# A change to a kernel

A Trainium2 kernel in Tile. Each change is traced through the code before it is run; then its result is given, and at the end why.

## The inputs

From the reference program:

~~~python
D_MODEL = 1024
BATCH = 1
SEQ = 512
DEPTH = 1
CHUNK = 64
Q_BLOCK = 128
EPS = 1e-6
DN_HEADS = 8
DN_DK = 128
DN_DV = 128
DN_CONV = 4
MLA_HEADS = 8
MLA_NOPE = 128
MLA_ROPE = 64
MLA_DV = 128
MLA_KV_RANK = 256
ROPE_THETA = 10000.0
D_FF = 2816
FFN_CONV = 3
DN_QK = DN_HEADS * DN_DK
DN_V = DN_HEADS * DN_DV
MLA_QD = MLA_HEADS * (MLA_NOPE + MLA_ROPE)
MLA_VD = MLA_HEADS * MLA_DV
IN_SPLITS = (DN_QK, DN_QK, DN_V, DN_V, DN_HEADS, DN_HEADS, MLA_QD, MLA_KV_RANK, MLA_ROPE, D_MODEL, D_MODEL)
D_IN = DN_QK * 2 + DN_V * 2 + DN_HEADS * 2 + MLA_QD + MLA_KV_RANK + MLA_ROPE + 2 * D_MODEL
PLE_DIM = 256
BRANCH_WIDTH = D_MODEL // 2
N_BRANCH = 4
SG_BLOCK = 128
SG_GROUPS = 4
SG_WIDTH = BRANCH_WIDTH
GLA_HEADS = 4
GLA_DK = 64
GLA_DV = BRANCH_WIDTH // GLA_HEADS
GLA_RANK = 16
GLA_TAU = 16.0
ATT_HEADS = 8
ATT_HD = BRANCH_WIDTH // ATT_HEADS
ATT_BAND = 9
MAX_REL = 256
REL_TABLE = CHUNK + MAX_REL
CONV_WIDTH = BRANCH_WIDTH
CONV_K = 31
D_FF_2 = 4 * D_MODEL
def setup_inputs(seed=0):
    out = dict(first_inputs(seed))
    for name, value in second_inputs(seed + 1).items():
        if name != "x":
            out[name + "_2"] = value
    return out
def setup_inputs(seed=0):
    import zlib
    import numpy as np
    out = dict(_drawn_inputs(seed))
    spreads = {}
    factors = {'norm1_w': 8.0,
     'dn_norm_w': 8.0,
     'mla_kv_norm_w': 8.0,
     'mla_w_uk': 3.143,
     'mla_q_norm_w': 8.0,
     'mla_k_norm_w': 8.0,
     'norm2_w': 7.398,
     'ffn_conv_b': 26.603,
     'sg_ln_g_2': 35.832,
     'sg_ln_b_2': 64.0,
     'gla_b_a_2': 16.563,
     'gla_norm_g_2': 31.984,
     'conv_dw_b_2': 70.896,
     'conv_ln_g_2': 200.0,
     'conv_ln_b_2': 200.0,
     'b_gate_2': 51.735,
     'norm3_g_2': 200.0,
     'b_ple_gate_2': 200.0,
     'norm1_g_2': 5.079,
     'sg_b_2': 25.296,
     'gla_w_a2_2': 4.927,
     'att_rel_bias_2': 31.533,
     'norm2_g_2': 8.0,
     'p_2': 8.0,
     'w_ple_gate_2': 8.0,
     'w_ple_2': 8.0}
    for name, (base, spread) in spreads.items():
        noise = np.random.default_rng([zlib.crc32(name.encode()), seed]).standard_normal(out[name].shape)
        drawn = base * np.exp(spread * noise) if base else spread * noise
        out[name] = __import__('jax').numpy.asarray(drawn.astype(out[name].dtype))
    for name, factor in factors.items():
        out[name] = (out[name] * factor).astype(out[name].dtype)
    return out
~~~

## The kernel

This version passes the check below. Parts that the changes do not touch are left out, as marked.

~~~python
from contextlib import ExitStack
import numpy as np
import concourse.bass as bass
import concourse.tile as tile
from concourse import mybir
F32 = mybir.dt.float32
F32R = mybir.dt.float32r
I32 = mybir.dt.int32
AF = mybir.ActivationFunctionType
ALU = mybir.AluOpType
AX = mybir.AxisListType
P = 128
T = 512
D = 1024
KD = 8
EPS = 1e-6
# ... lines 17 to 24 left out
VO = {}
# ... lines 26 to 48 left out
DNAMES = {_n for _n, _ in DCONSTS}
# ... lines 50 to 52 left out
def constants():
    out = np.zeros((P, NCST), np.float32)
    outd = np.zeros((P, NDCST), np.float32)
    def put(name, a):
        o, n = CO[name]
        (outd if name in DNAMES else out)[:, o:o + n] = a
# ... lines 59 to 61 left out
    put("ident", np.eye(P))
    put("ones", 1.0)
    put("bdones", half[:, None] == half[None, :])
    put("onesA", (half == 0)[:, None] * np.ones((1, P)))
    put("onesB", (half == 1)[:, None] * np.ones((1, P)))
    tri = (j % 64)[:, None] <= i64[None, :]
    put("tri", tri)
    put("trin", np.where(tri, 0.0, NEG))
    put("trit", (half[:, None] == half[None, :]) & (j[:, None] <= j[None, :]))
    sel = np.zeros((P, 16))
    for h in range(2):
        for kind in range(2):
            for p in range(4):
                sel[64 + kind * 8 + 2 * p + h, h * 8 + kind * 4 + p] = 1.0
    put("sel", sel)
    put("eye16", np.eye(16).reshape(1, 256))
    put("inv", (10000.0 ** (-np.arange(32, dtype=np.float64) / 32)).astype(np.float32)[j % 32][:, None])
# ... lines 79 to 83 left out
    put("cst", cst)
    put("sgn", np.where((j % 64) < 32, -1.0, 1.0)[:, None])
# ... lines 86 to 91 left out
def layout(i):
# ... lines 93 to 121 left out
    a["vecs"] = np.ascontiguousarray(np.concatenate([parts[n] for n, _ in VECS], axis=1))
# ... lines 123 to 125 left out
    a["crow"] = np.ascontiguousarray(i["c"][0].reshape(1, D))
    w = i["w_in"][0]
    o = np.cumsum([0, 1024, 1024, 1024, 1024, 8, 8, 1536, 256, 64, 1024, 1024])
    q3 = w[:, o[6]:o[7]].reshape(D, 8, 192)
    a["w_dn"] = wtiles(w[:, :4096])
    a["w_misc"] = np.ascontiguousarray(
        np.concatenate([w[:, o[8]:o[9]], w[:, o[4]:o[6]]], axis=1).reshape(KD, P, 80).transpose(1, 0, 2))
    a["w_qn"] = wtiles(q3[:, :, :128].reshape(D, 1024))
    a["w_qr"] = wtiles(q3[:, :, 128:].reshape(D, 512))
    a["w_ckv"] = wtiles(w[:, o[7]:o[8]])
    a["w_gdn"] = wtiles(w[:, o[9]:o[10]])
    a["w_gml"] = wtiles(w[:, o[10]:o[11]])
    a["w_uk"] = wtiles(i["mla_w_uk"][0])
    a["w_uv"] = np.ascontiguousarray(i["mla_w_uv"][0].reshape(2, P, 4, 256).transpose(2, 1, 0, 3))
    for n in ("w_out_dn", "w_out_mla", "w_o"):
        a[n] = wtiles(i[n][0])
    a["ffn_up"] = wtiles(i["ffn_w_up"][0])
    a["ffn_down"] = wtiles(i["ffn_w_down"][0])
    w = i["w_in_2"][0]
    o = np.cumsum([0, 512, 512, 256, 256, 512, 512, 16, 512, 512, 512, 512, 512])
    def tok(m):
        return np.ascontiguousarray(m.reshape(KD, P, 2, 256).transpose(2, 1, 0, 3))
    for n, k in (("w_su", 0), ("w_gq", 2), ("w_gk", 3), ("w_gr", 5), ("w_aq", 7), ("w_ak", 8), ("w_ca", 10),
                 ("w_cg", 11)):
        a[n] = wtiles(w[:, o[k]:o[k + 1]])
    for n, k in (("w_sv", 1), ("w_gv", 4), ("w_av", 9)):
        a[n] = tok(w[:, o[k]:o[k + 1]])
    a["w_ga"] = np.ascontiguousarray(w[:, o[6]:o[7]].reshape(KD, P, 16).transpose(1, 0, 2))
    a["w_a2"] = np.ascontiguousarray(i["gla_w_a2_2"][0])
    a["sg_g"] = np.ascontiguousarray(i["sg_ln_g_2"])
    a["sg_bb"] = np.ascontiguousarray(i["sg_ln_b_2"])
    a["sg_w"] = np.ascontiguousarray(i["sg_w_2"][0].transpose(2, 0, 1))
    a["sg_b"] = np.ascontiguousarray(i["sg_b_2"][0].reshape(1, 512))
    r = i["att_rel_bias_2"][0]
    a["relp"] = np.ascontiguousarray(np.pad(r, ((0, 0), (64, 256)), mode="edge")[:, ::-1])
    a["w_br"] = np.stack([wtiles(i["w_branch_2"][0, n]) for n in range(4)])
    a["w_ga4"] = np.stack([wtiles(i["w_gate_2"][0, n]) for n in range(4)])
    a["w_out2"] = wtiles(i["w_out_2"][0])
    a["w_ff1"] = wtiles(i["w_ff1_2"][0])
    a["w_ff2"] = wtiles(i["w_ff2_2"][0])
    a["w_pg"] = wtiles(i["w_ple_gate_2"][0])
    a["w_ple"] = wtiles(i["w_ple_2"][0])
    return a
def merge(*lists):
    items = []
    for pri, l in enumerate(lists):
        lo, hi, l = l if isinstance(l, tuple) else (0.0, 0.9 if pri == 0 else 1.0, l)
        for i, f in enumerate(l):
            items.append((lo + (hi - lo) * (i + 0.5) / len(l), pri, i, f))
# ... lines 175 to 180 stand in the diff
def _body(ctx, tc, A):
    nc = tc.nc
    PS = bass.MemoryType.PSUM
    def pool(name, bufs=1, space=None, side="left"):
        if space is None:
            return tc.tile_pool(name=name, bufs=bufs, side=side, reuse_waits="tile")
        return tc.tile_pool(name=name, bufs=bufs, space=space, reuse_waits="tile")
    const = ctx.enter_context(pool("const"))
    CS = const.tile([P, NCST], F32, name="CS")
    VS = const.tile([P, NV], F32, name="VS")
    mod = const.tile([P, 48], F32, name="mod")
    s1 = const.tile([P, KD], F32, name="s1")
    s2 = const.tile([P, KD], F32, name="s2")
    krraw = const.tile([64, T], F32, name="krraw")
    CH = 1024
    DC = [None]
    SP = [None]
    def C(name, i=0, n=None):
        o, m = CO[name]
        t = DC[0] if name in DNAMES else CS
        return t[:, o + i:o + (m if n is None else i + n)]
    def V(name, i=0, n=1):
        o, _ = VO[name]
        return VS[:, o + i:o + i + n]
    eps = C("cst", 0, 1)
    table = [None]
    before, group = [], []
    def after(i, others):
        for o in others:
            tc.add_manual_dep(i.ins, o.ins.name,
                              mybir.DependencyInfo(mybir.DependencyClass.NoSync, mybir.DependencyReason.DATA),
                              reason="table set order")
    def actf(func, **kw):
        if func not in (AF.Ln, AF.Exp):
            i = nc.scalar.activation(func=func, **kw)
            after(i, group)
            before.append(i)
            table[0] = None
            return i
        if table[0] is None:
            table[0] = tc.keep_in_program_order(nc.scalar.preload_act_table_set("natural_log_exp_and_others"))
            after(table[0], before)
            before.clear()
            group.clear()
        i = nc.scalar.activation(func=func, **kw)
        after(i, [table[0]])
        group.append(i)
        return i
    def acts(func, **kw):
        i = nc.scalar.activation(func=func, **kw)
        before.append(i)
        table[0] = None
        return i
    def rsqrt(pl, src, n, scale, bias):
# ... lines 235 to 237 left out
        nc.vector.tensor_scalar(out=a, in0=src, scalar1=scale, scalar2=bias, op0=ALU.mult, op1=ALU.add)
# ... lines 239 to 241 left out
        for _ in range(3):
# ... lines 243 to 246 left out
    def split_by(src, s, hi, lo):
        nc.scalar.activation(out=hi, in_=src, func=AF.Copy, scale=s)
        nc.vector.scalar_tensor_tensor(out=lo, in0=src, scalar=s, in1=hi.bitcast(F32), op0=ALU.mult, op1=ALU.subtract)
    def split(src, hi, lo):
        nc.scalar.activation(out=hi, in_=src, func=AF.Copy)
        nc.vector.tensor_tensor(out=lo, in0=src, in1=hi.bitcast(F32), op=ALU.subtract)
    def wload(src, kt, n):
        sp = SP[0]
        raw = sp.tile([P, CH], F32, tag="raw", name="raw", bufs=2)
        hi = sp.tile([P, CH], F32R, tag="hi", name="hi")
        lo = sp.tile([P, CH], F32R, tag="lo", name="lo")
        m = kt * n
        nc.sync.dma_start(out=raw[:, :m].rearrange("p (k c) -> p k c", k=kt), in_=src)
        split(raw[:, :m], hi[:, :m], lo[:, :m])
        return (hi[:, :m].rearrange("p (k c) -> p k c", k=kt), lo[:, :m].rearrange("p (k c) -> p k c", k=kt))
    def mm3(ps, wh, wl, xh, xl, start, stop):
        nc.tensor.matmul(ps, wh, xh, start=start, stop=False)
        nc.tensor.matmul(ps, wh, xl, start=False, stop=False)
        nc.tensor.matmul(ps, wl, xh, start=False, stop=stop)
    PSM = [None]
    def proj(w, xs, kt=KD, m=P, k0=0, ps=None, start=True, stop=True):
        xh, xl = xs
        wh, wl = w if isinstance(w, tuple) else wload(w, kt, m)
        if ps is None:
            ps = PSM[0].tile([P, T], F32, tag="mm", name="mm")
        o = ps if m == P else ps[:m]
        for k in range(kt):
            mm3(o, wh[:, k], wl[:, k], xh[:, k0 + k], xl[:, k0 + k],
                start and k == 0, stop and k == kt - 1)
        return ps
    def ada_steps(pl):
# ... lines 278 to 280 left out
        def one(j):
            if j % 4 == 0:
                st["am"] = pl.tile([P, 4, 2], F32, tag="am", name="am", bufs=2)
            for jj in (j, j + 1):
                for q in range(2):
                    raw = pl.tile([P, T], F32, tag="adraw", name="adraw", bufs=2)
                    qs = slice(q * T, q * T + T)
                    nc.sync.dma_start(out=raw, in_=A["w_adaT"][8 + jj][:, qs])
                    nc.vector.tensor_tensor_reduce(out=raw, in0=raw, in1=cb[:, qs], scale=1.0, scalar=0.0,
                                                   op0=ALU.mult, op1=ALU.add, accum_out=st["am"][:, jj % 4, q:q + 1])
            if j % 4 == 2:
                o = mod[:, 14 + j:18 + j]
                nc.vector.tensor_tensor(out=o, in0=st["am"][:, :, 0], in1=st["am"][:, :, 1], op=ALU.add)
                nc.vector.tensor_tensor(out=o, in0=o, in1=V("b_ada", 14 + j, 4), op=ALU.add)
        st = {}
        return [lambda j=j: one(j) for j in range(0, 32, 2)]
    def rms_rstd(pl, pst, src, kt, n, eps_ap):
        ps = pst.tile([P, T], F32, tag="st", name="stps")
        acc = None
        for k in range(kt):
            sq = pl.tile([P, T], F32, tag="sq", name="sq", bufs=2)
            nc.scalar.activation(out=sq, in_=src(k), func=AF.Square)
# ... lines 303 to 320 left out
    H2t = hp_.tile([P, 2, KD, T], F32R, name="H")
    H = (H2t[:, 0], H2t[:, 1])
    rctx = ExitStack()
    oap = rctx.enter_context(pool("oap", 1, side="right"))
    kqp = rctx.enter_context(pool("kqp", 3, side="right"))
    PRE = {}
    with pool("st0", 4, PS) as pst, pool("w0", 1) as w0:
# ... lines 328 to 338 left out
        def rows(j, m):
            raw = w0.tile([P, 2, D], F32, tag="ad", name="ad2", bufs=6)
# ... lines 341 to 345 left out
        def cols_(c0, m):
            ps = pst.tile([P, T], F32, tag="st", name="adrow")
            for q in range(2):
                raw = w0.tile([P, 4, T], F32, tag="ad", name="ad4", bufs=6)
# ... lines 350 to 355 left out
            pc = pst.tile([P, T], F32, tag="st", name="adcol")
# ... lines 357 to 359 left out
        def modulate(k0, k1):
            nc.vector.scalar_tensor_tensor(out=s1[:, k0:k1], in0=mod[:, 8 + k0:8 + k1], scalar=1.0,
                                           in1=V("norm1_w", k0, k1 - k0), op0=ALU.add, op1=ALU.mult)
            for k in range(k0, k1):
                nc.scalar.activation(out=X0[:, k], in_=X0[:, k], func=AF.Identity, scale=s1[:, k:k + 1],
                                     bias=mod[:, k:k + 1])
                split(X0[:, k], H[0][:, k], H[1][:, k])
        ss = pst.tile([P, T], F32, tag="st", name="ssx")
# ... lines 368 to 381 left out
        PRE[8] = wload(A["w_dn"][8], KD, P)
        PRE["misc"] = wload(A["w_misc"], KD, 80)
# ... lines 384 to 388 left out
    dA = dctx.enter_context(pool("dA"))
    dB = dctx.enter_context(pool("dB"))
    dpx = ExitStack()
    pst = dpx.enter_context(pool("pst", 1, PS))
    ppre = dpx.enter_context(pool("ppre", 1, PS))
# ... lines 394 to 399 left out
        return dB.tile([P, 8, 4], F32, name=name)
    beta, G, gc, egc, kds = small("beta"), small("G"), small("gc"), small("egc"), small("kds")
    eglA, eglB = small("eglA"), small("eglB")
    al, t1, t2 = small("al"), small("t1"), small("t2")
    ea = dB.tile([P, 4], F32, name="ea")
    bc4 = [P, 8, 4]
    mab = dA.tile([80, T], F32, tag="cacc", name="mab", bufs=2)
    def misc():
        mps = proj(PRE.pop("misc"), H, m=80)
        nc.scalar.activation(out=krraw, in_=mps[0:64], func=AF.Copy)
        nc.scalar.activation(out=mab[64:80], in_=mps[64:80], func=AF.Copy)
    def ab():
        aps = ppre.tile([P, T], F32, tag="pre", name="aps")
        selap = C("sel")
        for c in range(8):
            for h in range(2):
                nc.tensor.matmul(aps[64 * h:64 * h + 64, c * 8:c * 8 + 8], mab[64:80, c * 64:c * 64 + 64],
                                 selap[64:80, h * 8:h * 8 + 8], start=True, stop=True)
        apv = aps[:, 0:64].rearrange("p (c e) -> p c e", e=8)
        acts(func=AF.Tanh, out=beta, in_=apv[:, :, 4:8], scale=0.5)
        nc.vector.tensor_scalar(out=beta, in0=beta, scalar1=0.5, scalar2=0.5, op0=ALU.mult, op1=ALU.add)
        nc.vector.tensor_tensor(out=al, in0=apv[:, :, 0:4], in1=V("dn_dt", 0, 4).unsqueeze(1).to_broadcast(bc4),
                                op=ALU.add)
        actf(AF.Exp, out=ea, in_=V("dn_alog", 0, 4))
        nc.scalar.activation(out=t1, in_=al, func=AF.Abs)
        actf(AF.Exp, out=t1, in_=t1, scale=-1.0)
        actf(AF.Ln, out=t1, in_=t1, bias=C("cst", 1, 1))
        nc.vector.tensor_scalar(out=t2, in0=al, scalar1=0.0, scalar2=None, op0=ALU.max)
        nc.vector.tensor_tensor(out=t2, in0=t2, in1=t1, op=ALU.add)
        nc.vector.scalar_tensor_tensor(out=G, in0=t2, scalar=-1.0, in1=ea.unsqueeze(1).to_broadcast(bc4),
                                       op0=ALU.mult, op1=ALU.mult)
    def decay():
        gps = ppre.tile([P, T], F32, tag="pre", name="gps")
        Gf = G.rearrange("p c e -> p (c e)")
        for n, lh in enumerate(("trit", "bdones", "onesA", "onesB")):
            nc.tensor.matmul(gps[:, n * 32:n * 32 + 32], C(lh), Gf, start=True, stop=True)
        def gv(n):
            return gps[:, n * 32:n * 32 + 32].rearrange("p (c e) -> p c e", e=4)
        nc.vector.tensor_copy(out=gc, in_=gv(0))
        actf(AF.Exp, out=egc, in_=gc)
        nc.vector.tensor_tensor(out=t1, in0=gv(1), in1=gc, op=ALU.subtract)
        actf(AF.Exp, out=kds, in_=t1)
        actf(AF.Exp, out=eglA, in_=gv(2))
        actf(AF.Exp, out=eglB, in_=gv(3))
    tri_b = C("tri").unsqueeze(1).to_broadcast([P, 8, 64])
    trin_b = C("trin").unsqueeze(1).to_broadcast([P, 8, 64])
    ATT = [dB.tile([P, 4, P], F32, name=f"att{n}") for n in range(4)]
    for t in ATT:
        nc.gpsimd.memset(t, 0.0)
    Cl16 = dA.tile([P, 4, P], F32, name="Cl16")
    Cl32 = dA.tile([P, 4, P], F32, name="Cl32")
    nc.gpsimd.memset(Cl16, 0.0)
# ... lines 452 to 459 stand in the diff
            nc.vector.scalar_tensor_tensor(out=acc[:, s:], in0=ps[:, :T - s], scalar=V("dn_conv", widx * 4 + 3 - s),
                                           in1=acc[:, s:], op0=ALU.mult, op1=ALU.add)
# ... lines 462 to 487 stand in the diff
            ssp = pst.tile([P, T], F32, tag="st", name="ssp")
            for s in range(4):
                kind, h = divmod(s, 2)
                sq = dA.tile([P, 8, 64], F32, tag="dsq", name="dsq", bufs=2)
                nc.scalar.activation(out=sq, in_=st["KQ"][:, :, s], func=AF.Square)
                for c in range(8):
                    nc.tensor.matmul(ssp[64 * h:64 * h + 64, kind * 8 + c:kind * 8 + c + 1], sq[:, c],
                                     C("ones", 0, 1), start=True, stop=True)
            a, r = rsqrt(dB, ssp[:, 0:16], 16, 1.0, EPS)
            rq = dB.tile([P, 8], F32, tag="rq", name="rq", bufs=2)
            egq = dB.tile([P, 8], F32, tag="egq", name="egq", bufs=2)
            rki = dB.tile([P, 8], F32, tag="rki", name="rki")
            bp = dB.tile([P, 8], F32, tag="bp", name="bp")
            kdp = dB.tile([P, 8], F32, tag="kdp", name="kdp")
            nc.vector.tensor_tensor(out=bp, in0=r[:, 0:8], in1=r[:, 0:8], op=ALU.mult)
            nc.vector.tensor_tensor(out=bp, in0=bp, in1=beta[:, :, p], op=ALU.mult)
            nc.vector.tensor_tensor(out=st["E"], in0=st["E"], in1=bp.unsqueeze(2).to_broadcast(bc), op=ALU.mult)
            nc.vector.tensor_tensor(out=kdp, in0=bp, in1=kds[:, :, p], op=ALU.mult)
            nc.vector.tensor_tensor(out=rki, in0=a[:, 0:8], in1=r[:, 0:8], op=ALU.mult)
            nc.vector.tensor_scalar(out=rq, in0=r[:, 8:16], scalar1=float(128.0 ** -0.5), scalar2=None, op0=ALU.mult)
            nc.vector.tensor_tensor(out=egq, in0=rq, in1=egc[:, :, p], op=ALU.mult)
            st["rq"], st["egq"], st["rki"], st["kdp"] = rq, egq, rki, kdp
        def estep():
            GT = dA.tile([P, 8, 64], F32, tag="dsq", name="GT", bufs=2)
            nc.vector.tensor_tensor(out=GT, in0=tri_b, in1=G[:, :, p].unsqueeze(2).to_broadcast(bc), op=ALU.mult)
            gb = pst.tile([P, T], F32, tag="st", name="gb")
            nc.tensor.matmul(gb, C("bdones"), GT.rearrange("p c t -> p (c t)"), start=True, stop=True)
            E = dA.tile([P, 8, 64], F32, tag="E", name="E")
            nc.vector.tensor_tensor(out=E, in0=gb.rearrange("p (c t) -> p c t", t=64),
                                    in1=gc[:, :, p].unsqueeze(2).to_broadcast(bc), op=ALU.subtract)
            nc.vector.tensor_tensor(out=E, in0=E, in1=trin_b, op=ALU.add)
            acts(func=AF.Exp, out=E, in_=E)
            st["E"] = E
            st["C"] = dA.tile([P, 8, 64], F32, tag="C", name="C")
            st["kd"], st["ut"], st["wt"], st["U"], st["X"], st["kp"], st["vt"] = [], [], [], [], [], [], []
        def kkstep(b):
            KQ, E, Cc = st["KQ"], st["E"], st["C"]
            kk = ppre.tile([P, 4, P], F32, tag="pre", name="kk")
            for c4 in range(4):
                c = 4 * b + c4
                for h in range(2):
                    nc.tensor.matmul(kk[64 * h:64 * h + 64, c4].rearrange("p (a t) -> p a t", a=2),
                                     KQ[:, c, h], KQ[:, c, h::2], start=True, stop=True)
            cs = slice(4 * b, 4 * b + 4)
            at = ATT[(2 * p + b) % 4]
            nc.vector.tensor_tensor(out=Cc[:, cs], in0=kk[:, :, 0:64], in1=E[:, cs], op=ALU.mult)
            for h in range(2):
                r0 = 64 * h
                nc.vector.tensor_tensor(out=at[r0:r0 + 64, :, r0:r0 + 64], in0=kk[r0:r0 + 64, :, 64:128],
# ... lines 537 to 544 left out
        def tk(b):
            tp = ppre.tile([P, 4, P], F32, tag="pre", name="tpk")
            for c4 in range(4):
                nc.tensor.transpose(tp[:, c4], st["KQ"][:, 4 * b + c4, 0:2].rearrange("p h t -> p (h t)"), C("ident"))
            kp = dA.tile([P, 4, P], F32, tag="kp", name="kp", bufs=2)
# ... lines 550 to 554 left out
            st["kp"].append(kp)
            st["kd"].append(kd)
        def tv(b):
            tp = ppre.tile([P, 4, P], F32, tag="pre", name="tpv")
            for c4 in range(4):
                nc.tensor.transpose(tp[:, c4], st["vf"][:, 4 * b + c4].rearrange("p h t -> p (h t)"), C("ident"))
# ... lines 561 to 563 left out
            st["vt"].append(vt)
        def load_bk():
            st["BK"] = dA.tile([64, 16, 16], F32, tag="BK", name="BK")
            st["UK"] = dA.tile([64, 16, 16], F32, tag="UK", name="UK")
            nc.sync.dma_start(out=st["BK"], in_=A["scr"][p][0])
            nc.vector.tensor_copy(out=st["UK"].rearrange("p a b -> p (a b)"), in_=C("eye16")[0:64])
        def subst(ks):
            BK, UK = st["BK"], st["UK"]
            for k in ks:
                w = 16 - k
                TK = dA.tile([64, 256], F32, tag="TK", name="TK")
                tk = TK[:, :k * w].rearrange("p (a b) -> p a b", a=k)
                nc.vector.tensor_tensor(out=tk, in0=BK[:, 0:k, k:k + 1].to_broadcast([64, k, w]),
                                        in1=UK[:, k:k + 1, k:16].to_broadcast([64, k, w]), op=ALU.mult)
                nc.vector.tensor_tensor(out=UK[:, 0:k, k:16], in0=UK[:, 0:k, k:16], in1=tk, op=ALU.subtract)
        def wback():
# ... lines 580 to 585 left out
            for b in range(2):
                U = dB.tile([P, 4, P], F32, tag="U", name="U", bufs=3)
                Xb = dA.tile([P, 4, P], F32, tag="Xb", name="Xb", bufs=2)
# ... lines 589 to 595 left out
                                          in_=scr[1, q0:q0 + 4].rearrange("c j i -> j c i"))
                        nc.sync.dma_start(out=Xb[r0:r0 + 16, :, r0:r0 + 16],
                                          in_=scr[2, q0:q0 + 4].rearrange("c j i -> j c i"))
                st["U"].append(U)
                st["X"].append(Xb)
        def bdmm(lh, rh):
            pp = ppre.tile([P, 4, P], F32, tag="pre", name="pp")
            for c4 in range(4):
                nc.tensor.matmul(pp[:, c4], lh[:, c4], rh[:, c4], start=True, stop=True)
            return pp
        def lvl_steps(b):
            cs = slice(4 * b, 4 * b + 4)
            t = {}
            def s0():
                Cc = st["C"]
                for g in range(4):
                    r0 = 32 * g
                    i0 = (r0 % 64) + 16
                    nc.scalar.activation(out=Cl16[r0:r0 + 16, :, r0 + 16:r0 + 32], in_=Cc[r0:r0 + 16, cs, i0:i0 + 16],
                                         func=AF.Copy)
                for h in range(2):
                    r0 = 64 * h
                    nc.scalar.activation(out=Cl32[r0:r0 + 32, :, r0 + 32:r0 + 64], in_=Cc[r0:r0 + 32, cs, 32:64],
                                         func=AF.Copy)
                t["P"] = dA.tile([P, 4, P], F32, tag="Pb", name="Pb")
                pp = bdmm(Cl16, st["X"][b])
                nc.scalar.activation(out=t["P"], in_=pp, func=AF.Copy)
            def s1():
                Xb = st["X"][b]
                pp = bdmm(st["U"][b], t["P"])
                nc.vector.tensor_tensor(out=Xb, in0=Xb, in1=pp, op=ALU.subtract)
            def s2():
                U = st["U"][b]
                pp = bdmm(t["P"], U)
                nc.vector.tensor_tensor(out=U, in0=U, in1=pp, op=ALU.subtract)
            def s3():
                t["P"] = dA.tile([P, 4, P], F32, tag="Pb", name="Pb2")
                pp = bdmm(Cl32, st["X"][b])
                nc.scalar.activation(out=t["P"], in_=pp, func=AF.Copy)
            def s5():
                pp = bdmm(st["U"][b], st["vt"][b])
                ut = dB.tile([P, 4, P], F32, tag="ut", name="ut", bufs=3)
                nc.scalar.activation(out=ut, in_=pp, func=AF.Copy)
                st["ut"].append(ut)
            def s6():
                pp = bdmm(st["kp"][b], st["U"][b])
                wt = dB.tile([P, 4, P], F32, tag="wt", name="wt", bufs=3)
                nc.scalar.activation(out=wt, in_=pp, func=AF.Copy)
                st["wt"].append(wt)
            return [s0, s1, s2, s3, s2, s5, s6]
        def gap():
            pass
        early = ([estep, sums] + [lambda b=b: kkstep(b) for b in range(2)] + [load_bk]
                 + [lambda f=f, b=b: f(b) for b in range(2) for f in (tk, tv)]
                 + [lambda ks=ks: subst(ks) for ks in (range(15, 11, -1), range(11, 8, -1), range(8, 4, -1), range(4, 0, -1))]
                 + [wback])
        return early, lvl_steps(0), lvl_steps(1)
    def chain_steps(p):
        st = ST[p]
        def state(c):
            b, c4 = divmod(c, 4)
            if c == 0:
                st["o"] = dB.tile([P, 8, P], F32, tag="o", name="o")
                st["ss"] = dB.tile([P, 8], F32, tag="os", name="os", bufs=2)
                st["vn"] = st["ut"][0][:, 0]
                return
            S = st["S"]
            pw = pch.tile([P, P], F32, tag="c1", name="pw")
            for h in range(2):
                nc.tensor.matmul(pw[64 * h:64 * h + 64], st["wt"][b][:, c4, 64 * h:64 * h + 64], S[:, h],
                                 start=True, stop=True)
            vn = dB.tile([P, P], F32, tag="vn", name="vn", bufs=2)
            nc.vector.tensor_tensor(out=vn, in0=st["ut"][b][:, c4], in1=pw, op=ALU.subtract)
            st["vn"] = vn
            pc = pch.tile([P, 2, P], F32, tag="c2", name="pc")
            for h in range(2):
                nc.tensor.matmul(pc[64 * h:64 * h + 64, 1], st["KQ"][:, c, 2 + h], S[:, h], start=True, stop=True)
            st["pc"] = pc
        def update(c):
            b, c4 = divmod(c, 4)
            o, vn, S = st["o"], st["vn"], st.get("S")
            if c < 7:
                Sn = dB.tile([P, 2, P], F32, tag="S", name="S", bufs=2)
                for h in range(2):
                    ss = psS.tile([P, P], F32, tag="S", name="ss")
                    nc.tensor.matmul(ss, st["kd"][b][64 * h:64 * h + 64, c4], vn[64 * h:64 * h + 64],
                                     start=True, stop=True)
                    if c == 0:
                        nc.vector.tensor_copy(out=Sn[:, h], in_=ss)
                    else:
                        egl = (eglA, eglB)[h]
                        nc.vector.scalar_tensor_tensor(out=Sn[:, h], in0=S[:, h], scalar=egl[:, c, p:p + 1],
                                                       in1=ss, op0=ALU.mult, op1=ALU.add)
                st["S"] = Sn
            pc = st["pc"] if c else pch.tile([P, 2, P], F32, tag="c2", name="pc")
            nc.tensor.matmul(pc[:, 0], ATT[(2 * p + b) % 4][:, c4], vn, start=True, stop=True)
            nc.scalar.activation(out=o[:, c], in_=pc[:, 0], func=AF.Copy, scale=st["rq"][:, c:c + 1])
            if c > 0:
                nc.vector.scalar_tensor_tensor(out=o[:, c], in0=pc[:, 1], scalar=st["egq"][:, c:c + 1], in1=o[:, c],
                                               op0=ALU.mult, op1=ALU.add)
            junk = dB.tile([P, P], F32, tag="junk", name="junk")
            nc.scalar.activation(out=junk, in_=o[:, c], func=AF.Square, accum_out=st["ss"][:, c:c + 1])
        def post():
            o, os = st["o"], st["ss"]
            _, r = rsqrt(dB, os, 8, 1.0 / 128, EPS)
            nc.vector.tensor_tensor(out=o, in0=o, in1=r.unsqueeze(2).to_broadcast([P, 8, P]), op=ALU.mult)
            for b in range(2):
                tp = pch.tile([P, 4, P], F32, tag="c2", name="tpo")
                for c4 in range(4):
                    nc.tensor.transpose(tp[:, c4], o[:, 4 * b + c4], C("ident"))
                for h in range(2):
                    sl = slice(256 * b, 256 * b + 256)
                    nc.vector.scalar_tensor_tensor(
                        out=OA[:, 2 * p + h, sl].rearrange("p (c t) -> p c t", t=64), in0=tp[:, :, 64 * h:64 * h + 64],
                        scalar=V("dn_nw"), in1=st[f"zs{h}"][:, sl].rearrange("p (c t) -> p c t", t=64),
                        op0=ALU.mult, op1=ALU.mult)
# ... lines 712 to 723 stand in the diff
    NADA = (0, 2, 2, 2, 4, 6)
    late = []
    for t in range(6):
        ch = chain_steps(t - 2) if t >= 2 else []
        pr = l0 = l1 = []
        g0 = [misc, ab, decay] if t == 0 else []
        if 1 <= t <= 4:
# ... lines 731 to 740 stand in the diff
    OB = oap.tile([P, KD, T], F32, tag="oab", name="OB")
    PI = 3.1415925
    yg = rctx.enter_context(pool("yg2", 1, side="right"))
    mctx = ExitStack()
    def ya_step(m):
        yp = proj(A["w_out_dn"][m], (OAs[:, 0], OAs[:, 1]))
        g = GT4[m // 4][:, m % 4]
        nc.vector.scalar_tensor_tensor(out=g, in0=g, scalar=1.0, in1=yp, op0=ALU.add, op1=ALU.mult)
    mpx = ExitStack()
    pst = mpx.enter_context(pool("mst", 1, PS))
    psc = mpx.enter_context(pool("psc", 2, PS))
    ptp = mpx.enter_context(pool("ptp", 1, PS))
    pov = mpx.enter_context(pool("pov", 1, PS))
    m1 = mctx.enter_context(pool("m1"))
    ckh = m1.tile([P, 2, T], F32R, name="ckh")
    ckl = m1.tile([P, 2, T], F32R, name="ckl")
    cosT = m1.tile([P, T], F32, name="cosT")
    sinT = m1.tile([P, T], F32, name="sinT")
    krh = m1.tile([P, T], F32R, name="krh")
    krl = m1.tile([P, T], F32R, name="krl")
    ksq = m1.tile([P, T], F32, name="ksq")
    def rope(raw, wn, wsn, dst, pl):
        sw = pl.tile([P, T], F32, tag="rsw", name="rsw", bufs=1)
        for b in range(4):
            s0 = 32 * (b ^ 1)
            nc.sync.dma_start(out=sw[32 * b:32 * b + 32], in_=raw[s0:s0 + 32])
        nc.vector.scalar_tensor_tensor(out=dst, in0=raw, scalar=V(wn), in1=cosT, op0=ALU.mult, op1=ALU.mult)
        nc.vector.scalar_tensor_tensor(out=sw, in0=sw, scalar=V(wsn), in1=sinT, op0=ALU.mult, op1=ALU.mult)
        nc.vector.tensor_tensor(out=dst, in0=dst, in1=sw, op=ALU.add)
    with pool("m0") as m0:
        pi = m0.tile([P, T], I32, name="pi")
        nc.sync.dma_start(out=pi, in_=A["pos"].to_broadcast([P, T]))
        an = m0.tile([P, T], F32, name="an")
        tn = m0.tile([P, T], F32, name="tn")
        nc.vector.tensor_copy(out=tn, in_=pi)
        nc.vector.tensor_scalar(out=an, in0=tn, scalar1=C("inv"), scalar2=None, op0=ALU.mult)
        nc.vector.tensor_scalar(out=tn, in0=an, scalar1=float(1.0 / (2 * np.pi)), scalar2=None, op0=ALU.mult)
        nc.vector.tensor_scalar(out=tn, in0=tn, scalar1=12582912.0, scalar2=None, op0=ALU.add)
        nc.vector.tensor_scalar(out=tn, in0=tn, scalar1=-12582912.0, scalar2=None, op0=ALU.add)
        for cc in (C1, C2, C3):
            nc.vector.scalar_tensor_tensor(out=an, in0=tn, scalar=-cc, in1=an, op0=ALU.mult, op1=ALU.add)
        nc.vector.tensor_scalar(out=an, in0=an, scalar1=PI, scalar2=-PI, op0=ALU.min, op1=ALU.max)
        actf(AF.Sin, out=sinT, in_=an)
        nc.scalar.activation(out=tn, in_=an, func=AF.Abs)
        actf(AF.Sin, out=cosT, in_=tn, scale=-1.0, bias=C("cst", 3, 1))
        nc.vector.tensor_scalar(out=sinT, in0=sinT, scalar1=C("sgn"), scalar2=None, op0=ALU.mult)
        ckv = m0.tile([P, 2, T], F32, name="ckv")
        for m in range(2):
            ps = proj(A["w_ckv"][m], H)
            nc.scalar.activation(out=ckv[:, m], in_=ps, func=AF.Copy)
# ... lines 791 to 807 left out
    VT2 = kqp.tile([P, 2, 4, 2, P], F32, tag="KQ", name="VT2")
    MS = [dict() for _ in range(4)]
    def BLOCKS(sc, tr, pv):
        return [(sc, 0), (sc, 1), (tr, 0), (pv, 0), (tr, 1), (sc, 2), (pv, 1), (tr, 2), (sc, 3), (pv, 2), (tr, 3), (pv, 3)]
    def stageA(h):
        hp, hh = divmod(h, 2)
        st = MS[hp]
        rr = slice(64 * hh, 64 * hh + 64)
        def vstep():
            wh, wl = wload(A["w_uv"][hp], 2, 256)
            VT = VT2[:, hp % 2]
            for th in range(2):
                ps = PSM[0].tile([P, 2, 256], F32, tag="mm", name="vps")
# ... lines 821 to 829 left out
        def qrstep():
            qrr = m2.tile([P, T], F32, tag="qrr", name="qrr", bufs=1)
            ps = proj(A["w_qr"][hp], H)
# ... lines 833 to 846 left out
        def qstep():
            qps = proj(A["w_qn"][h], H)
            sq = squares(qps)
            nc.vector.tensor_tensor(out=sq[rr], in0=sq[rr], in1=st["qsq"][rr], op=ALU.add)
            s_ = pst.tile([P, T], F32, tag="st", name="mst")
# ... lines 852 to 860 left out
        def kstep():
            kps = proj(A["w_uk"][h], (ckh, ckl), kt=2)
            sq = squares(kps)
            nc.vector.tensor_tensor(out=sq[0:64], in0=sq[0:64], in1=ksq[0:64], op=ALU.add)
            s_ = pst.tile([P, T], F32, tag="st", name="mst")
# ... lines 866 to 876 left out
        st = MS[hp]
# ... lines 878 to 921 left out
    def gml(m):
        gp = proj(A["w_gml"][m], H)
        sgs[m] = yg.tile([P, T], F32, tag="sg", name="sg", bufs=3)
        acts(func=AF.Tanh, out=sgs[m], in_=gp, scale=0.5)
    for t in range(9):
# ... lines 927 to 931 left out
        merge(sb, sa, yf)
    mpx.close()
    mctx.close()
    with pool("mx") as mx_:
# ... lines 936 to 939 left out
        def yb(m):
            yp = proj(A["w_out_mla"][m], (OBs[:, 0], OBs[:, 1]))
# ... lines 942 to 965 left out
        def norm_fin(acc, pst, power, n=D):
            ps = pst.tile([P, T], F32, tag="st", name="nps")
# ... lines 968 to 972 left out
        def xsplit(dst, k, g):
            nc.scalar.activation(out=dst[:, 0, k], in_=X[:, k], func=AF.Copy, scale=g)
            nc.vector.scalar_tensor_tensor(out=dst[:, 1, k], in0=X[:, k], scalar=g, in1=dst[:, 0, k].bitcast(F32),
# ... lines 976 to 983 left out
        for m in range(8):
            ps = proj(A["w_o"][m], (MXs[:, 0], MXs[:, 1]))
# ... lines 986 to 989 left out
    psm = PSM[0]
# ... lines 991 to 995 left out
    with pool("f2", 2) as f2, pool("fst", 1, PS) as pst:
        H2 = hx.tile([P, 2, KD, T], F32R, tag="H", name="H2")
# ... lines 998 to 1001 left out
        for q in range(2):
            wh, wl = wload(A["w_ple"][4 * q:4 * q + 4].rearrange("m p k c -> p m k c"), 8, P)
            for m4 in range(4):
                ps = psm.tile([P, T], F32, tag="mm", name="plps")
# ... lines 1006 to 1018 left out
        with pool("f1") as f1:
            FF = f1.tile([P, 2, 22, T], F32R, name="FF")
            for f in range(22):
                pa = proj(A["ffn_up"][f], (H2h, H2l))
# ... lines 1023 to 1028 left out
                pv = proj(A["ffn_up"][22 + f], (H2h, H2l))
                nc.vector.tensor_tensor(out=fa, in0=pv, in1=fa, op=ALU.mult)
                split(fa, FF[:, 0, f], FF[:, 1, f])
            XU = hx.tile([P, 2, KD, T], F32R, tag="H", name="XU")
            acc = norm_new()
            for m in range(8):
                ps = None
                for k0, k1 in ((0, 8), (8, 15), (15, 22)):
                    ps = proj(A["ffn_down"][m][:, k0:k1], (FF[:, 0], FF[:, 1]), kt=k1 - k0, k0=k0, ps=ps,
                              start=(k0 == 0), stop=(k1 == 22))
# ... lines 1039 to 1046 left out
    XN_ = (XN[:, 0], XN[:, 1])
    XU_ = (XU[:, 0], XU[:, 1])
    MG = x1p.tile([P, KD, T], F32, name="MG")
    sgp = bctx.enter_context(pool("sgp", 2))
    def tok_steps(w, dst_fn):
        ws = {}
        def one(hf, tb):
            if tb == 0:
                ws[hf] = [wload(w[hf][:, 4 * q:4 * q + 4], 4, 256) for q in range(2)]
            ps = psm.tile([P, T], F32, tag="mm", name="tps")
            ts = slice(tb * P, tb * P + P)
            o_ = ps[:, :256]
            for k in range(KD):
                wh, wl = ws[hf][k // 4]
                xh, xl = XN[:, 0, k, ts], XN[:, 1, k, ts]
                nc.tensor.matmul(o_, xh, wh[:, k % 4], start=(k == 0), stop=False)
                nc.tensor.matmul(o_, xh, wl[:, k % 4], start=False, stop=False)
                nc.tensor.matmul(o_, xl, wh[:, k % 4], start=False, stop=(k == KD - 1))
            dst_fn(tb, slice(hf * 256, hf * 256 + 256), o_)
        return [lambda hf=hf, tb=tb: one(hf, tb) for hf in range(2) for tb in range(4)]
    def branch_steps(n, Y, last=None):
        def one(m):
            gp = proj(A["w_ga4"][n, m], XN_)
            sg = sgp.tile([P, T], F32, tag="sg", name="bsg")
            acts(AF.Tanh, out=sg, in_=gp, scale=0.5, bias=hs[:, n * 8 + m:n * 8 + m + 1])
            yp = proj(A["w_br"][n, m], Y(), kt=4)
            if n == 0:
                nc.vector.scalar_tensor_tensor(out=MG[:, m], in0=sg, scalar=1.0, in1=yp, op0=ALU.add, op1=ALU.mult)
            else:
                nc.vector.scalar_tensor_tensor(out=sg, in0=sg, scalar=1.0, in1=yp, op0=ALU.add, op1=ALU.mult)
                nc.vector.tensor_tensor(out=MG[:, m], in0=MG[:, m], in1=sg, op=ALU.add)
            if last is not None:
                last(m)
        return [lambda m=m: one(m) for m in range(8)]
# ... lines 1081 to 1089 left out
    pst = cpx.enter_context(pool("cst", 1, PS))
# ... lines 1091 to 1094 left out
    def conf_proj(m):
        raw = m < 2
        src = XU_ if raw else XN_
        gp = proj(A["w_cg"][m], src)
        sg = sgp.tile([P, T], F32, tag="sg", name="csg")
        if raw:
            nc.vector.tensor_tensor(out=sg, in0=gp, in1=rstd1, op=ALU.mult)
            acts(AF.Tanh, out=sg, in_=sg, scale=0.5)
        else:
            acts(AF.Tanh, out=sg, in_=gp, scale=0.5)
        ap_ = proj(A["w_ca"][m], src)
# ... lines 1106 to 1123 left out
    def xn_steps():
        def one(k):
            h = ca.tile([P, T], F32, tag="nh", name="nh", bufs=2)
            nc.vector.scalar_tensor_tensor(out=h, in0=X[:, k], scalar=V("n1g", k), in1=rstd1, op0=ALU.mult, op1=ALU.mult)
            split(h, XN[:, 0, k], XN[:, 1, k])
        return [lambda k=k: one(k) for k in range(KD)]
# ... lines 1130 to 1137 left out
    def yad(i):
        if YAD[0] is None:
            YAD[0] = hx.tile([P, 2, 2, 4, T], F32R, tag="H", name="YAD")
# ... lines 1141 to 1144 left out
    dst = dpx.enter_context(pool("dst", 1, PS))
# ... lines 1146 to 1156 left out
    def su(m):
        ps = proj(A["w_su"][m], XN_)
        acts(AF.Gelu_apprx_tanh, out=u[:, m], in_=ps)
    mvs = sa.tile([P, 4, 2], F32, name="mvs")
    def sln():
# ... lines 1162 to 1165 left out
        _, r = rsqrt(sa, mvs[:, :, 1], 4, 1.0, EPS)
# ... lines 1167 to 1171 left out
    def smix(g):
        Y = yad(0)
        ps = dst.tile([P, T], F32, tag="st", name="mxp")
# ... lines 1175 to 1185 left out
    merge(dense, conv_list[:13])
# ... lines 1187 to 1199 left out
    def g_a():
        ps = proj(A["w_ga"], XN_, m=16)
        nc.scalar.activation(out=gar, in_=ps[0:16], func=AF.Copy)
    def g_k(m):
        ps = proj(A["w_gk"][m], XN_)
        nc.scalar.activation(out=kg[:, m], in_=ps, func=AF.Copy)
    def g_q(m):
        ps = proj(A["w_gq"][m], XN_)
# ... lines 1208 to 1211 left out
        ps = pst.tile([P, T], F32, tag="st", name="cps")
# ... lines 1213 to 1235 left out
    merge(glap + br0[0:4], conv_list[13:])
# ... lines 1237 to 1242 left out
    pst = gst
# ... lines 1244 to 1246 left out
    def g_pre(m):
        ps = gst.tile([P, T], F32, tag="st", name="zps")
# ... lines 1249 to 1271 left out
        tp = gst.tile([P, 4, P], F32, tag="st", name="tpg")
# ... lines 1273 to 1293 left out
        op_ = gst.tile([P, 4, P], F32, tag="st", name="ogp")
# ... lines 1295 to 1302 left out
    def g_norm():
        _, r = rsqrt(gs, ost.rearrange("p a h -> p (a h)"), 16, 1.0 / 128, EPS)
# ... lines 1305 to 1309 left out
    def g_r(h):
        rg = gs.tile([P, T], F32, tag="rg", name="rg", bufs=1)
        ps = proj(A["w_gr"][h], XN_)
# ... lines 1313 to 1318 left out
        tp = gst.tile([P, 4, P], F32, tag="st", name="tpo2")
# ... lines 1320 to 1331 left out
    merge(scan[0], br0[4:8], cfin[:2])
    merge(scan[1], cfin[2:], avt)
# ... lines 1334 to 1337 left out
    merge([g_norm] + [f for h in range(4) for f in (lambda h=h: g_r(h), lambda h=h: g_fin(h))], br3[0:3])
# ... lines 1339 to 1351 left out
    def qk(hp, kind):
        ps = proj(A["w_aq" if kind == 0 else "w_ak"][hp], XN_)
        sc = 0.125 if kind == 0 else 1.0
        ts = [ba.tile([P, T], F32R, tag=f"qk{kind}{i}", name=f"qk{kind}{i}", bufs=2) for i in range(2)]
        if kind == 1:
            kls = [ba.tile([P, T], F32R, tag=f"kl{i}", name=f"kl{i}", bufs=2) for i in range(2)]
        for i, t in enumerate(ts):
            hi, ot = slice(64 * i, 64 * i + 64), slice(64 - 64 * i, 128 - 64 * i)
            nc.scalar.activation(out=t[hi], in_=ps[hi], func=AF.Copy, scale=sc)
            if kind == 1:
                nc.scalar.activation(out=t[ot], in_=ps[hi], func=AF.Copy)
                nc.gpsimd.memset(kls[i][ot].bitcast(F32), 0.0)
            nc.vector.scalar_tensor_tensor(out=t[ot] if kind == 0 else kls[i][hi], in0=ps[hi], scalar=sc,
                                           in1=t[hi].bitcast(F32), op0=ALU.mult, op1=ALU.subtract)
        QK[hp, kind] = ts if kind == 0 else ts + kls
# ... lines 1367 to 1370 left out
        st = {}
# ... lines 1372 to 1421 left out
    merge(band, br3[3:] + branch_steps(1, lambda: (YB[:, 0], YB[:, 1])))
# ... lines 1423 to 1431 left out
    HN = hx.tile([P, 2, KD, T], F32R, tag="H", name="HN")
    acc = norm_new()
    for m in range(8):
        ps = proj(A["w_out2"][m], (MS[:, 0], MS[:, 1]))
# ... lines 1436 to 1441 left out
    with pool("lp", 1) as lp, pool("lp2", 2) as lp2, pool("hst", 2, PS) as pst:
# ... lines 1443 to 1445 left out
        with pool("hp3", 1) as hp3:
            for half in range(2):
                F2 = hp3.tile([P, 2, 16, T], F32R, tag="F2", name="F2")
                for f in range(16):
                    ps = proj(A["w_ff1"][16 * half + f], (HN[:, 0], HN[:, 1]))
# ... lines 1451 to 1454 left out
                if half == 1:
                    HG = hx.tile([P, 2, KD, T], F32R, tag="H", name="HG")
                    acc = norm_new()
                for m in range(8):
                    ps = None
                    for q in range(2):
                        k0 = 16 * half + 8 * q
                        ps = proj(A["w_ff2"][m][:, k0:k0 + 8], (F2[:, 0], F2[:, 1]), k0=8 * q, ps=ps,
# ... lines 1463 to 1472 left out
        def gate(m, gp, sl):
            w = sl.stop - sl.start
            sg = lp2.tile([P, T], F32, tag="sg", name="psg")[:, :w]
            nc.vector.tensor_tensor(out=sg, in0=gp, in1=r3[:, sl], op=ALU.mult)
# ... lines 1477 to 1485 left out
            ps = pst.tile([P, T], F32, tag="st", name="nps")[:, :w]
# ... lines 1487 to 1489 left out
        def final_out(sl, ks):
            w = sl.stop - sl.start
            t = lp2.tile([P, FO, w], F32, tag="fo", name="fo", bufs=4)
            for i, k in enumerate(ks):
# ... lines 1494 to 1498 left out
        for m in range(7):
            ple(m, gate(m, proj(A["w_pg"][m], (HG[:, 0], HG[:, 1])), slice(0, T)), slice(0, T))
        wh, wl = wload(A["w_pg"][7], KD, P)
        gps = []
        for sl in halves:
            gp = psm.tile([P, T], F32, tag="mm", name="gph")[:, :T // 2]
            for k in range(KD):
                mm3(gp, wh[:, k], wl[:, k], HG[:, 0, k, sl], HG[:, 1, k, sl], k == 0, k == KD - 1)
            gps.append(gp)
# ... lines 1508 to 1516 left out
def kernel(**inputs):
# ... lines 1518 to 1520 left out
    arrays, A = {}, {}
    for name, a in layout({k: np.asarray(v) for k, v in inputs.items()}).items():
        arrays[f"in_{name}"] = a
        A[name] = nc.dram_tensor(f"in_{name}", a.shape, mybir.dt.from_np(a.dtype), kind="ExternalInput").ap()
    A["scr"] = nc.dram_tensor("scr", (4, 3, 64, 16, 16), F32, kind="Internal").ap()
    A["toep"] = nc.dram_tensor("toep", (8, P, T), F32, kind="Internal").ap()
    A["ple"] = nc.dram_tensor("ple", (P, KD, T), F32, kind="Internal").ap()
    A["out"] = nc.dram_tensor("out_0_dram", (P, KD, T), F32, kind="ExternalOutput").ap()
# ... lines 1529 to 1533 left out
~~~

## The check

Each version is built for the chip and then run in the instruction-level simulator with its race detector on. The run must end, and the outputs must be finite and agree with the reference within bounds. A version can fail by a data race, a semaphore race, a deadlock, NaN or inf, wrong values, a read of memory that it has not written, or a refusal by the build. The simulator fills memory that was never written with NaN and refuses most reads of bytes that still belong to an earlier tile. Tile gives a tile its slot at its first write; tiles of one tag take their slots in the order in which the code first writes them, while other ready work may be reordered; a deadlock over slots is found when the kernel is built.

## Change 1, to the kernel above

~~~diff
--- before.py
+++ after.py
@@ -175,6 +175,22 @@
     items.sort(key=lambda t: t[:3])
     for it in items:
         it[3]()
+def merge_slots(pj, ch, pr, l0, late, ad, g0):
+    n = len(pj)
+    slots = [[] for _ in range(n)]
+    def put(l, a, b):
+        for i, f in enumerate(l):
+            slots[min(n - 1, int(n * (a + (b - a) * i / len(l))))].append(f)
+    put(ch, 0, 1.0)
+    put(late, 0, 0.43)
+    put(pr, 0, 0.62)
+    put(l0, 0.62, 1.0)
+    put(ad, 0, 0.5)
+    put(g0, 0, 0.6)
+    for f, s in zip(pj, slots):
+        f()
+        for g in s:
+            g()
 def body(tc, A):
     with ExitStack() as ctx:
         _body(ctx, tc, A)
@@ -452,8 +468,15 @@
     nc.gpsimd.memset(Cl32, 0.0)
     ST = [dict() for _ in range(4)]
     bc = [P, 8, 64]
-    def conv_silu(widx, dst):
-        ps = proj(PRE.pop(widx, A["w_dn"][widx]), H)
+    def half_proj(src, st, done):
+        def first():
+            st["w"] = src if isinstance(src, tuple) else wload(src, KD, P)
+            st["ps"] = proj((st["w"][0][:, 0:4], st["w"][1][:, 0:4]), H, kt=4, stop=False)
+        def second():
+            ps = proj((st["w"][0][:, 4:8], st["w"][1][:, 4:8]), H, kt=4, k0=4, ps=st["ps"], start=False)
+            done(ps)
+        return [first, second]
+    def conv_silu(widx, dst, ps):
         acc = dA.tile([P, T], F32, tag="cacc", name="cacc", bufs=2)
         nc.scalar.activation(out=acc, in_=ps, func=AF.Copy, scale=V("dn_conv", widx * 4 + 3))
         for s in range(1, 4):
@@ -462,26 +485,28 @@
         acts(func=AF.Silu, out=dst, in_=acc.rearrange("p (c t) -> p c t", t=64))
     def proj_steps(p):
         st = ST[p]
-        def one(kind, h):
+        def one(kind, h, ps):
             if "KQ" not in st:
                 st["KQ"] = kqp.tile([P, 8, 4, 64], F32, tag="KQ", name="KQ")
             if kind == 2 and "vf" not in st:
                 st["vf"] = dA.tile([P, 8, 2, 64], F32, tag="vf", name="vf", bufs=2)
             if kind == 0:
-                conv_silu(8 + 2 * p + h, st["KQ"][:, :, h])
+                conv_silu(8 + 2 * p + h, st["KQ"][:, :, h], ps)
             elif kind == 1:
-                conv_silu(2 * p + h, st["KQ"][:, :, 2 + h])
+                conv_silu(2 * p + h, st["KQ"][:, :, 2 + h], ps)
             else:
-                conv_silu(16 + 2 * p + h, st["vf"][:, :, h])
-        return [lambda kind=kind, h=h: one(kind, h) for kind in range(3) for h in range(2)]
+                conv_silu(16 + 2 * p + h, st["vf"][:, :, h], ps)
+        return [f for kind in range(3) for h in range(2)
+                for f in half_proj(PRE.pop((8, 0, 16)[kind] + 2 * p + h, A["w_dn"][(8, 0, 16)[kind] + 2 * p + h]), {},
+                                   lambda ps, kind=kind, h=h: one(kind, h, ps))]
     def z_steps(p):
         st = ST[p]
-        def one(h):
+        def one(h, zps):
             zs = dB.tile([P, T], F32, tag=f"zs{h}", name=f"zs{h}")
-            zps = proj(A["w_dn"][24 + 2 * p + h], H)
             acts(func=AF.Silu, out=zs, in_=zps)
             st[f"zs{h}"] = zs
-        return [lambda h=h: one(h) for h in range(2)]
+        return [f for h in range(2)
+                for f in half_proj(A["w_dn"][24 + 2 * p + h], {}, lambda ps, h=h: one(h, ps))]
     def pre_steps(p):
         st = ST[p]
         def sums():
@@ -712,12 +737,11 @@
         return [lambda f=f, c=c: f(c) for c in range(8) for f in (state, update)] + [post]
     GT4 = []
     def gate_steps(wg, ms, tiles, alloc):
-        def one(m):
+        def one(m, gp):
             if m % 4 == 0:
                 tiles.append(alloc())
-            gp = proj(A[wg][m], H)
             acts(func=AF.Tanh, out=tiles[m // 4][:, m % 4], in_=gp, scale=0.5)
-        return [lambda m=m: one(m) for m in ms]
+        return [f for m in ms for f in half_proj(A[wg][m], {}, lambda ps, m=m: one(m, ps))]
     def g_alloc():
         return kqp.tile([P, 4, T], F32, tag="KQ", name="GT4")
     adas = ada_steps(dA)
@@ -731,10 +755,10 @@
             pr, l0, l1 = pre_steps(t - 1)
         pj = proj_steps(t) if t < 4 else gate_steps("w_gdn", range(4 * (t - 4), 4 * (t - 4) + 4), GT4, g_alloc)
         if t >= 2:
-            pj[2:2] = z_steps(t - 2)
+            pj[4:4] = z_steps(t - 2)
         na = NADA[t]
         ad, adas = adas[:na], adas[na:]
-        merge((0, 0.9, ch), (0, 0.68, pr), (0.7, 1, l0), (0.04, 0.27, late), pj, (0, 0.5, ad), (0, 0.6, g0))
+        merge_slots(pj, ch, pr, l0, late, ad, g0)
         late = l1
     dpx.close()
     dctx.close()
~~~

### Trace

1. The diff, hunk by hunk.
- `merge_slots` is new. It places each list after items of `pj`, at slot `int(n*(a+(b-a)*i/len))`, in the order ch, late, pr, l0, ad, g0.
- `half_proj` is new. It opens a `"mm"` PSUM group with k 0..3 and closes it in a second step with k 4..7. It holds the `"hi"`/`"lo"` weight tiles across both steps.
- `conv_silu` takes `ps` as an argument. `proj_steps` now gives 12 items, and its `PRE.pop` moves to list-building time.
- `z_steps` gives 4 items.
- `gate_steps` gives 8 items for four m values.
- The insertion `pj[2:2]` becomes `pj[4:4]`, and `merge(...)` becomes `merge_slots(...)`. This changes the code order on tags `pre`, `kp`, `ut`, `wt` and `KQ`.

2. Does the split accumulation remain one group? The first half calls `proj(..., kt=4, stop=False)`, so `start and k == 0` is true at k=0 only. The second passes `start=False`, `k0=4`, `ps=st["ps"]`, so it reads `xh[:, 4+k]` with weight columns `[:, 4:8]`, locally 0..3. The last product has `stop=True`. That is 24 matmuls, one of them with start. The Trainium skill's PSUM page says a start clears bits over the whole bank for the quadrants written. A foreign start would have to land in the same bank, and each `mm` tile fills its own 2 KiB bank. The sum survives.

3. Do the weights exist under the names used? For t=0, `(8, 0, 16)[kind] + 2 * p + h` gives 8, 9, 0, 1, 16, 17, the indices `conv_silu` also uses. `PRE[8]` is filled before the loop, and `isinstance(src, tuple)` takes it. Each `half_proj` call receives a fresh `{}`, and every closure binds its `kind`, `h` or `m` by default argument. Names and indices agree.

4. Can `misc` between two halves starve `mm`? At t=0, n=12, and g0 lands at int(12*0.6*i/3) = 0, 2, 4. `misc` therefore runs between first and second of weight 8, and needs a second `mm` slot while the first is held. The buffer count of the pool behind `PSM` is in lines left out, so this place stays undetermined.

5. Are Python list reads satisfied? `state(4)` is ch item 8 of 17 and needs `st["ut"][1]` and `st["wt"][1]` from late items 5 and 6. For n=16, state(4) is at int(7.53)=7 and late item 6 is at int(16*0.43*6/7)=int(5.897)=5. For n=12 (t=4, 5) they are at int(5.65)=5 and int(4.42)=4. Producers come first in both, so no index error arises.

6. Are long-lived tiles reused in a workable order? At t=2, pr is `pre_steps(1)` and late is `lvl_steps(1)` of p=0.
- `C` has one buffer. Its old tile is last read by late `s0` in slot 0, while the new one is first written by `kkstep(0)`, pr item 2, in slot int(1.42)=1. This is in order.
- `Xb` has two. Its last late use is `s3`, item 3, slot 2, and `wback`, item 13, is in slot int(9.21)=9. In order.
- `U` has three. p=1 b=1 takes p=0 b=0's slot, free since t=1.
- `Cl16`/`Cl32` are rewritten by l0 from 0.62 on, after late ends.
- `KQ` has three slots for p=t, t-1 and t-2, and t-3 has ended.

7. `kp` has `bufs=2`, from `kp = dA.tile([P, 4, P], F32, tag="kp", name="kp", bufs=2)`. What order do its users have now? The early list is estep 0, sums 1, kkstep 2 and 3, load_bk 4, tk(0) 5, tv(0) 6, tk(1) 7, tv(1) 8, subst 9..12, wback 13, so its length is 14. With n=16, tk(1) is at int(16*0.62*7/14) = int(4.96) = 4. Late is `[s0, s1, s2, s3, s2, s5, s6]`, at slots 0, 0, 1, 2, 3, 4, 5. Late `s6`, which executes `bdmm(st["kp"][b], st["U"][b])` with b=1, stands in slot 5. So tk(1) of p=1 is written in code before the last read of p=0's `kp[1]`.

8. Was this crossing present before? Under the old `merge`, tk(1) had key 0.68*7.5/14 = 0.364 and s6 had 0.04+0.23*6.5/7 = 0.254. The old order was s6 first; the change reverses it.

9. Is a `kp` slot free for tk(1) at that point? First writes run p0b0, p0b1, p1b0, p1b1. p0b0 was last read by l0's s6 at t=1, so p1b0 gets its slot in tk(0). p1b0 is itself needed by l0 of p=1 from slot 9 on. p0b1 awaits late s6. Both slots are held, and p1b1 can be written only after late s6 has read p0b1.

10. Could late s6 be scheduled ahead of the blocked write, since ready work may be reordered? It needs `pp = ppre.tile(..., tag="pre")`. The pool is `pool("ppre", 1, PS)`, one slot. tk(1) has `tp = ppre.tile([P, 4, P], F32, tag="pre", name="tpk")`, earlier in code, and tiles of one tag are first written in code order. So `tp` takes the slot before s6's `pp`. `tp` leaves it only after its readers have finished. The fill of `kp` and `kd` is in lines 550 to 554, left out. The printed transposes into `tp` have no other visible consumer than those two tiles, which are appended just after. If `kp` comes out of `tp`, the cycle closes: kp write waits on s6's read of old kp, s6 waits on slot `pre`, `pre` waits on tk(1)'s copy into kp.

11. Do the other trips escape? t=3 also has n=16 and gives the same slots. At t=4, n=12, tk(1) is at int(3.72)=3 and s6 at int(4.42)=4, crossed again. t=1 has an empty late, so t=2 is the first trip affected. For `vt`, tv(1) is in slot 5 and late s5 in slot 4, with late placed ahead; that pair is in order.

12. Weighing. The split accumulation, the names and the list indices hold. The crossing of tk(1) with late s6 is fixed by arithmetic on every schedule, since both `kp` and `pre` counts are printed. No instruction runs on wrong data because slots are guarded, so the expected failure is a slot cycle found while building at t=2. The remaining doubt is the unseen copy in tk. The forecast is a deadlock.

Verdict before the run: it deadlocks (chance of passing: 7 in 100).

### Result

The version deadlocked.

~~~text
DeadlockException: Deadlock detected!
Tile U_2534 (needed by I-2536, InstMemset from kernel.py::614) is waiting for a slot of tag 'U' (without tag= or offset=, a tile's tag is its name) of pool 'dB' (bufs=3); all of that tag's slots are held by U_1688, U_1708, U_956.
Tile Xb_2535 (needed by I-2537, InstMemset from kernel.py::615) is waiting for a slot of tag 'Xb' (without tag= or offset=, a tile's tag is its name) of pool 'dA' (bufs=2); all of that tag's slots are held by Xb_1689, Xb_1709.
Tile pp_1515 (needed by I-1516, InstMatmult from kernel.py::629) is waiting for a slot of tag 'pre' of pool 'ppre' (bufs=1); all of that tag's slots are held by tpk_1467.
Tile kp_1472 (needed by I-1474, InstTensorTensor from kernel.py::576) is waiting for a slot of tag 'kp' (without tag= or offset=, a tile's tag is its name) of pool 'dA' (bufs=2); all of that tag's slots are held by kp_1415, kp_803.
Tile gb_2867 (needed by I-2868, InstMatmult from kernel.py::539) is waiting for a slot of tag 'st' of pool 'pst' (bufs=1); all of that tag's slots are held by ssp_2028.
Tile KQ_2121 (needed by I-2127, InstActivation from kernel.py::246) is waiting for a slot of tag 'KQ' (without tag= or offset=, a tile's tag is its name) of pool 'kqp' (bufs=3); all of that tag's slots are held by KQ_1275, KQ_337, KQ_691.
Tile UK_3090 (needed by I-3092, InstTensorCopy from kernel.py::594) is waiting for a slot of tag 'UK' (without tag= or offset=, a tile's tag is its name) of pool 'dA' (bufs=1); all of that tag's slots are held by UK_2221.
Tile zs0_2351 (needed by I-2352, InstActivation from kernel.py::246) is waiting for a slot of tag 'zs0' (without tag= or offset=, a tile's tag is its name) of pool 'dB' (bufs=1); all of that tag's slots are held by zs0_1505.
Tile mm_2467 (needed by I-2468, InstMatmult from kernel.py::279) is waiting for a slot of tag 'mm' (without tag= or offset=, a tile's tag is its name) of pool 'psm' (bufs=2); all of that tag's slots are held by mm_2274, mm_2381.
[cut]
~~~

## Trying a fix

Step 10 found this cycle: `kp_1472` waits while `kp_1415` and `kp_803` hold both slots, and `pp_1515` waits on `tpk_1467` for the one `pre` slot. `put(late, 0, 0.43)` sets the order; restoring the old end, 0.27, puts `s6` before both `tk` calls.

~~~diff
--- before.py
+++ after.py
@@ -183,5 +183,5 @@
             slots[min(n - 1, int(n * (a + (b - a) * i / len(l))))].append(f)
     put(ch, 0, 1.0)
-    put(late, 0, 0.43)
+    put(late, 0, 0.27)
     put(pr, 0, 0.62)
     put(l0, 0.62, 1.0)
~~~

With n=16, late `s6` falls in slot int(3.70)=3, level with `tk(0)` but placed ahead, and `tk(1)` is in 4. With n=12 the slots are 2, 2 and 3. Thus the old `kp` is read before its slot is wanted. No tile is added, and `state(4)` still follows its producers. The remaining waits look downstream; a hidden crossing in left-out lines, a race or a numeric fault is the remaining risk. Chance of passing: 88 in 100.

The patched version passed the check.

The patched version passed, which confirms that the end 0.27 removes the deadlock. It did not run on a chip. The patch cures the fault: late `s6` now stands before the `kp` write that needs its slot. It gives up part of the wider spread of `late`; the half projections and all other ranges stay. A third `kp` buffer would cost space, and was not run.

## Why change 1 failed

The deciding rule is from the check's statement: tiles of one tag are first written in the order in which the code writes them. The reader that would free the `kp` slot therefore cannot overtake an earlier writer of the `pre` tag, even though other ready work may be reordered. Before the change, the keys of `merge` protected these lines, with late `s6` at 0.254 and tk(1) at 0.364.

On a chip. The build stops while the instructions are being ordered, so no program exists and nothing reaches a chip.

The trace in hindsight. The forecast of a deadlock was right. Steps 7, 9 and 10 decided it. Step 10 rested on left-out lines for the write of `kp` out of `tp`; the message supports it, since an InstTensorTensor needs the new `kp` tile while the `tpk` tile holds `pre`. Step 4 left the `mm` count open; the message gives `psm` two buffers, so one held half-group leaves a slot for `misc`. Step 11's second crossing, at t=4, was not reached on its own in the failing version. In the patched version late `s6` is in slot 2 there and tk(1) in slot 3, so that crossing is gone too.

To carry over. When a change re-spaces interleaved step lists, compute for each shared tag whether a new tile's first write now precedes the last reader of the old tile whose slot it takes. Then check whether that reader, or work it depends on, needs a slot of a tag whose slots are all held by the blocked step or by work that waits for it.
